# A change to a kernel

A Trainium2 kernel in Tile. Each change is traced through the code before it is run; then its result is given, and at the end why.

## The inputs

From the reference program:

~~~python
D_MODEL = 1024
BATCH = 1
SEQ = 1024
DEPTH = 1
CHUNK = 64
HEAD_DIM = 64
N_HEADS_A = 8
N_HEADS_B = 8
WIDTH_A = N_HEADS_A * HEAD_DIM
WIDTH_B = N_HEADS_B * HEAD_DIM
LEFT_CHUNKS = 8
BAND = (LEFT_CHUNKS + 1) * CHUNK
REL_CLIP = 256
N_REL = 2 * REL_CLIP + 1
SB_BLOCK = 128
D_FF = -(-8 * D_MODEL // (3 * 256)) * 256
IN_COLS = 3 * WIDTH_A + 3 * WIDTH_B + 2 * D_MODEL
DEEPNORM_ALPHA = (2 * DEPTH) ** 0.25
DEEPNORM_BETA = (8 * DEPTH) ** -0.25
LN_EPS = 1e-5
kernel_name = "hybrid_chunk_relbias_stickbreaking_deepnorm"
_drawn_inputs = setup_inputs
def setup_inputs(seed: int = 0) -> dict:
    key = jax.random.key(seed)
    ks = jax.random.split(key, 16)
    D = D_MODEL
    x = jax.random.normal(ks[0], (BATCH, SEQ, D), jnp.float32)
    w_in = jax.random.normal(ks[1], (DEPTH, D, IN_COLS), jnp.float32) * D ** -0.5
    col_scale = jnp.concatenate([
        jnp.ones((2 * WIDTH_A,)), jnp.full((WIDTH_A,), DEEPNORM_BETA),
        jnp.ones((2 * WIDTH_B,)), jnp.full((WIDTH_B,), DEEPNORM_BETA),
        jnp.ones((2 * D,))]).astype(jnp.float32)
    w_in = w_in * col_scale
    b_gate = 0.01 * jax.random.normal(ks[2], (DEPTH, 2 * D), jnp.float32)
    rel_bias = 0.1 * jax.random.normal(ks[3], (DEPTH, N_HEADS_A, N_REL), jnp.float32)
    w_proj_a = jax.random.normal(ks[4], (DEPTH, WIDTH_A, D), jnp.float32) * WIDTH_A ** -0.5
    w_proj_b = jax.random.normal(ks[5], (DEPTH, WIDTH_B, D), jnp.float32) * WIDTH_B ** -0.5
    w_out = jax.random.normal(ks[6], (DEPTH, D, D), jnp.float32) * (D ** -0.5 * DEEPNORM_BETA)
    ln1_g = 1.0 + 0.02 * jax.random.normal(ks[7], (DEPTH, D), jnp.float32)
    ln1_b = 0.02 * jax.random.normal(ks[8], (DEPTH, D), jnp.float32)
    w_ffn_in = jax.random.normal(ks[9], (DEPTH, D, 2 * D_FF), jnp.float32) * D ** -0.5
    w_ffn_out = jax.random.normal(ks[10], (DEPTH, D_FF, D), jnp.float32) * (D_FF ** -0.5 * DEEPNORM_BETA)
    ln2_g = 1.0 + 0.02 * jax.random.normal(ks[11], (DEPTH, D), jnp.float32)
    ln2_b = 0.02 * jax.random.normal(ks[12], (DEPTH, D), jnp.float32)
    return {"x": x, "w_in": w_in, "b_gate": b_gate, "rel_bias": rel_bias,
            "w_proj_a": w_proj_a, "w_proj_b": w_proj_b, "w_out": w_out,
            "ln1_g": ln1_g, "ln1_b": ln1_b, "w_ffn_in": w_ffn_in,
            "w_ffn_out": w_ffn_out, "ln2_g": ln2_g, "ln2_b": ln2_b}
def setup_inputs(seed=0):
    import zlib
    import numpy as np
    out = dict(_drawn_inputs(seed))
    spreads = {}
    factors = {'b_gate': 64.0,
     'rel_bias': 8.0,
     'w_proj_a': 3.309,
     'ln1_g': 2.749,
     'ln1_b': 2.86,
     'ln2_g': 7.991,
     'ln2_b': 8.159}
    for name, (base, spread) in spreads.items():
        noise = np.random.default_rng([zlib.crc32(name.encode()), seed]).standard_normal(out[name].shape)
        drawn = base * np.exp(spread * noise) if base else spread * noise
        out[name] = __import__('jax').numpy.asarray(drawn.astype(out[name].dtype))
    for name, factor in factors.items():
        out[name] = (out[name] * factor).astype(out[name].dtype)
    return out
~~~

## The kernel

This version passes the check below.

~~~python
from contextlib import ExitStack
import numpy as np
import concourse.bacc as _bacc
import concourse.bass as bass
import concourse.tile as tile
from concourse import bass_utils, mybir
from concourse.masks import make_identity
from concourse._compat import with_exitstack
F32 = mybir.dt.float32
F32R = mybir.dt.float32r
BF16 = mybir.dt.bfloat16
AF = mybir.ActivationFunctionType
ALU = mybir.AluOpType
PSUM = bass.MemoryType.PSUM
DRAM = bass.MemoryType.DRAM
P = 128
S = 1024
D = 1024
KT = D // P
DH = 64
N_PAIR = 4
N_REL = 513
D_FF = 2816
NF = D_FF // P
FG = 2
ALPHA = 2.0 ** 0.25
EPS = 1e-5
BIG = 1e30
HW = 512
BUFS = dict(xt=16, qs=3, kh=3, kl=2, v=6, bw=6, kp=3, pt=3, yt=1, wr=2, wh=3, wl=3)
@with_exitstack
def hybrid_trunk_kernel(ctx: ExitStack, tc, x, w_in, b_gate, rel_bias, w_proj_a,
                        w_proj_b, w_out, ln1_g, ln1_b, w_ffn_in, w_ffn_out,
                        ln2_g, ln2_b, out):
    nc = tc.nc
    big = ctx.enter_context(tc.tile_pool(name="big", bufs=1))
    cst = ctx.enter_context(tc.tile_pool(name="cst", bufs=1))
    sml = ctx.enter_context(tc.tile_pool(name="sml", bufs=4))
    ps = ctx.enter_context(tc.tile_pool(name="ps", bufs=1, space=PSUM))
    dr = ctx.enter_context(tc.tile_pool(name="dr", bufs=1, space=DRAM))
    def slot(tag, name, dtype=F32):
        return big.tile([P, 1024], dtype, tag=tag, name=name, bufs=BUFS[tag])
    PSB = dict(mm=2, sc=3, tr=2, pv=1)
    def bank(tag, name):
        return ps.tile([P, HW], F32, tag=tag, name=name, bufs=PSB[tag])
    ident = cst.tile([P, P], F32, name="ident")
    make_identity(nc, ident)
    identb = cst.tile([P, P], BF16, name="identb")
    make_identity(nc, identb)
    maskb = cst.tile([P, P], BF16, name="maskb")
    nc.gpsimd.memset(maskb, 0.0)
    nc.gpsimd.affine_select(maskb, maskb, pattern=[[1, P]], compare_op=ALU.is_gt,
                            fill=-BIG, base=0, channel_multiplier=-1)
    neghalf = cst.tile([P, 1], F32, name="neghalf")
    nc.gpsimd.memset(neghalf, -0.5)
    xh = [slot("xt", f"xh{k}", F32R) for k in range(KT)]
    xl = [slot("xt", f"xl{k}", F32R) for k in range(KT)]
    def split_psum(dst_h, dst_l, src):
        nc.scalar.copy(dst_h, src)
        nc.vector.tensor_tensor(dst_l, src, dst_h.bitcast(F32), ALU.subtract)
    def load_w(pieces, name, hi_eng, tags=("wh", "wl")):
        raw = slot("wr", f"wr_{name}")
        hi = slot(tags[0], f"wh_{name}", F32R)
        lo = slot(tags[1], f"wl_{name}", F32R)
        for off, n, src in pieces:
            dst = raw[:, off:off + n]
            if len(src.shape) == 3:
                dst = dst.rearrange("p (k c) -> p k c", k=src.shape[1])
            nc.sync.dma_start(dst, src)
        if hi_eng is nc.scalar:
            nc.scalar.copy(hi, raw)
        else:
            hi_eng.tensor_copy(hi, raw)
        nc.vector.tensor_tensor(lo, raw, hi.bitcast(F32), ALU.subtract)
        return hi, lo
    def w_cols(w, c0, n=P):
        return w[:, c0:c0 + n].rearrange("(k p) c -> p k c", p=P)
    xraw = []
    for t in range(KT):
        xr = slot("bw", f"xraw{t}")
        nc.sync.dma_start(xr, x[t * P:(t + 1) * P, :])
        xraw.append(xr)
        if t % 4 == 3:
            hf = t // 4
            for k in range(KT):
                tp = bank("tr", f"xt_ps{hf}_{k}")
                for j in range(4):
                    nc.tensor.transpose(tp[:, j * P:(j + 1) * P],
                                        xraw[4 * hf + j][:, k * P:(k + 1) * P], ident)
                cs = slice(hf * HW, (hf + 1) * HW)
                split_psum(xh[k][:, cs], xl[k][:, cs], tp)
    rel_sb = slot("kp", "rel_sb")[0:8, 0:896]
    rel_in = slot("kp", "rel_in")[0:8, 0:N_REL]
    nc.sync.dma_start(rel_in, rel_bias)
    nc.vector.tensor_copy(rel_sb[:, 383:896], rel_in[:, ::-1])
    nc.vector.tensor_copy(rel_sb[:, 0:383], rel_in[:, 512:513].to_broadcast([8, 383]))
    rel_dr = dr.tile([8, 896], F32, name="rel_dr")
    nc.sync.dma_start(rel_dr, rel_sb)
    bg_in = slot("pt", "bg_in")[0:16, 0:P]
    nc.sync.dma_start(bg_in, b_gate.rearrange("(c p) -> c p", p=P))
    bg = cst.tile([P, 16], F32, name="bg")
    bg_ps = bank("tr", "bg_ps")
    nc.tensor.transpose(bg_ps[:, 0:16], bg_in, ident[0:16, 0:16])
    nc.vector.tensor_copy(bg, bg_ps[:, 0:16])
    def mm3(acc, pairs):
        n = len(pairs)
        i = 0
        for lh, ll, rh, rl in pairs:
            nc.tensor.matmul(acc, lh, rh, start=(i == 0), stop=False)
            nc.tensor.matmul(acc, lh, rl, start=False, stop=False)
            i += 1
            nc.tensor.matmul(acc, ll, rh, start=False, stop=(i == n))
    def project_v(base, grp):
        w = []
        for j in range(2):
            src = w_in[j * HW:(j + 1) * HW, base + grp * 256:base + (grp + 1) * 256]
            w.append(load_w([(0, 1024, src.rearrange("(k p) c -> p k c", p=P))],
                            f"v{base}_{grp}_{j}", nc.gpsimd))
        vs = [slot("v", f"v{base}_{grp}_{h}", F32R).rearrange("p (t c) -> p t c", t=8)
              for h in range(4)]
        for tt in range(0, 8, 2):
            acc = bank("mm", f"vps{base}_{grp}_{tt}")
            for u in range(2):
                ts_ = slice((tt + u) * P, (tt + u + 1) * P)
                pr = []
                for k in range(KT):
                    cs = slice((k % 4) * 256, (k % 4 + 1) * 256)
                    pr.append((xh[k][:, ts_], xl[k][:, ts_], w[k // 4][0][:, cs], w[k // 4][1][:, cs]))
                mm3(acc[:, u * 256:(u + 1) * 256], pr)
            a3 = acc.rearrange("p (t c) -> p t c", t=2)
            for h in range(4):
                split_psum(vs[h][:, tt:tt + 2, 0:DH], vs[h][:, tt:tt + 2, DH:P],
                           a3[:, :, h * DH:(h + 1) * DH])
        return vs
    def project_qk(base, pair, sgn):
        qs = [slot("qs", f"qs{base}_{pair}_{h}", F32R) for h in range(2)]
        kh = [slot("kh", f"kh{base}_{pair}_{h}", F32R) for h in range(2)]
        kl = slot("kl", f"kl{base}_{pair}", F32R)
        scale = 0.125 * sgn
        for which in range(2):
            c0 = base + which * 512 + pair * P
            wh, wl = load_w([(0, 1024, w_cols(w_in, c0))], f"qk{c0}", nc.gpsimd)
            for hf in range(2):
                cs = slice(hf * HW, (hf + 1) * HW)
                acc = bank("mm", f"qkps{c0}_{hf}")
                mm3(acc, [(wh[:, k * P:(k + 1) * P], wl[:, k * P:(k + 1) * P],
                           xh[k][:, cs], xl[k][:, cs]) for k in range(KT)])
                for h in range(2):
                    r = slice(h * DH, (h + 1) * DH)
                    o = slice((1 - h) * DH, (2 - h) * DH)
                    if which == 0:
                        nc.scalar.activation(qs[h][r, cs], acc[r], AF.Copy, scale=scale)
                        nc.vector.scalar_tensor_tensor(
                            qs[h][o, cs], acc[r], scale, qs[h][r, cs].bitcast(F32),
                            ALU.mult, ALU.subtract)
                    else:
                        nc.scalar.copy(kh[h][r, cs], acc[r])
                        nc.scalar.copy(kh[h][o, cs], acc[r])
                        nc.vector.tensor_tensor(kl[r, cs], acc[r],
                                                kh[h][r, cs].bitcast(F32), ALU.subtract)
        return qs, kh, kl
    def scores(name, qs, kh, kl, h, b, c0, n, masked):
        r = slice(h * DH, (h + 1) * DH)
        qsl = slice(b * P, (b + 1) * P)
        ksl = slice(b * P + c0, b * P + c0 + n)
        sc = bank("sc", name)
        nc.tensor.matmul(sc[:, 0:n], qs[:, qsl], kh[:, ksl], start=True, stop=False)
        if masked:
            nc.tensor.matmul(sc[:, 0:P], identb, maskb, start=False, stop=False)
        nc.tensor.matmul(sc[:, 0:n], qs[r, qsl], kl[r, ksl], start=False, stop=True)
        return sc
    def weigh_values(name, wt, g, reach, v, yt, h):
        pv = bank("pv", f"pv_{name}")
        first = True
        q0 = 4 * g
        kbs = [kb for kb in range(q0, 8)]
        kbs.sort(key=lambda kb: (not (kb - reach <= q0 and kb >= q0 + 3), kb))
        for i, kb in enumerate(kbs):
            lo_q = max(q0, kb - reach)
            hi_q = min(q0 + 3, kb)
            n = (hi_q - lo_q + 1) * P
            tp = bank("tr", f"tp_{name}_{kb}")
            for qb in range(lo_q, hi_q + 1):
                nc.tensor.transpose(tp[:, (qb - lo_q) * P:(qb - lo_q + 1) * P],
                                    wt[qb - q0][:, (kb - qb) * P:(kb - qb + 1) * P], ident)
            pt = slot("pt", f"pt_{name}_{kb}", F32R)
            split_psum(pt[:, 0:n], pt[:, HW:HW + n], tp[:, 0:n])
            cs = slice((lo_q - q0) * P, (lo_q - q0) * P + n)
            last = i == len(kbs) - 1
            mms = [(pv[:, cs], v[:, kb, :], pt[:, 0:n]),
                   (pv[0:DH, cs], v[:, kb, 0:DH], pt[:, HW:HW + n])]
            for u, (o_, l_, r_) in enumerate(mms[::-1] if last else mms):
                nc.tensor.matmul(o_, l_, r_, start=first, stop=(last and u == 1))
                first = False
        r = slice(h * DH, (h + 1) * DH)
        gs = slice(g * HW, (g + 1) * HW)
        nc.scalar.copy(yt[r, gs], pv[DH:P])
        nc.vector.tensor_tensor(yt[r, gs], pv[0:DH], yt[r, gs], ALU.add)
    def attend_a(head, h, qs, kh, kl, v, yt):
        braw = slot("kp", f"braw{head}")
        src = rel_dr[head:head + 1, 0:640]
        nc.sync.dma_start(braw[:, 0:640],
                          bass.AP(tensor=src.tensor, offset=src.offset, ap=[[1, P], [1, 640]]))
        bias = slot("kp", f"bias{head}")
        nc.scalar.activation(bias[:, 0:640], braw[:, 0:640][:, ::-1],
                             AF.Copy, scale=-1.0)
        nc.gpsimd.memset(bias[0:DH, 576:640], BIG)
        nc.gpsimd.memset(bias[DH:P, 0:DH], BIG)
        for g in range(2):
            wt = []
            for b in range(4 * g, 4 * g + 4):
                nm = f"a{head}_{b}"
                w = min(5, 8 - b) * P
                s = slot("bw", f"s_{nm}")
                st = sml.tile([P, 4], F32, name=f"st_{nm}", tag="st", bufs=8)
                cuts = [(0, 320), (320, 320)] if w == 640 else [(0, w)]
                for i, (c0, n) in enumerate(cuts):
                    sc = scores(f"sc_{nm}_{i}", qs, kh, kl, h, b, c0, n, False)
                    nc.vector.tensor_tensor_reduce(
                        out=s[:, c0:c0 + n], in0=sc[:, 0:n], in1=bias[:, c0:c0 + n],
                        op0=ALU.add, op1=ALU.min, scale=1.0,
                        scalar=(3.0e38 if i == 0 else st[:, 0:1]), accum_out=st[:, i:i + 1])
                m = len(cuts) - 1
                nc.scalar.activation(s[:, 0:w], s[:, 0:w], AF.Exp, bias=st[:, m:m + 1],
                                     scale=-1.0, accum_out=st[:, 2:3])
                nc.vector.reciprocal(st[:, 3:4], st[:, 2:3])
                nc.vector.tensor_scalar(s[:, 0:w], s[:, 0:w], st[:, 3:4], None, ALU.mult)
                wt.append(s)
            weigh_values(f"a{head}_{g}", wt, g, 4, v, yt, h)
    def attend_b(head, h, qs, kh, kl, v, yt):
        for g in range(2):
            wt = []
            for b in range(4 * g, 4 * g + 4):
                nm = f"b{head}_{b}"
                w = (8 - b) * P
                be = slot("bw", f"be_{nm}")
                kp = slot("kp", f"kp_{nm}")
                for c0 in range(0, w, HW):
                    n = min(HW, w - c0)
                    sc = scores(f"sc_{nm}_{c0}", qs, kh, kl, h, b, c0, n, c0 == 0)
                    nc.scalar.activation(kp[:, c0:c0 + n], sc[:, 0:n], AF.Sigmoid, scale=-1.0)
                    nc.scalar.activation(be[:, c0:c0 + n], sc[:, 0:n], AF.Sigmoid)
                nc.vector.tensor_tensor_scan(kp[:, 0:w - 1], kp[:, 0:w - 1], kp[:, 0:w - 1],
                                             1.0, ALU.mult, ALU.bypass)
                nc.vector.tensor_tensor(be[:, 1:w], be[:, 1:w], kp[:, 0:w - 1], ALU.mult)
                wt.append(be)
            weigh_values(f"b{head}_{g}", wt, g, 8, v, yt, h)
    y_dr = [dr.tile([P, 1024], F32, name=f"y_dr{i}") for i in range(8)]
    for br in range(2):
        base = br * 1536
        vs = None
        for pair in range(N_PAIR):
            if pair % 2 == 0:
                vs = project_v(base + 1024, pair // 2)
            qs, kh, kl = project_qk(base, pair, -1.0 if br == 0 else 1.0)
            yt = slot("yt", f"yt{br}_{pair}")
            for h in range(2):
                (attend_a, attend_b)[br](2 * pair + h, h, qs[h], kh[h], kl,
                                         vs[(pair % 2) * 2 + h], yt)
            nc.sync.dma_start(y_dr[br * 4 + pair], yt)
    gtag = ["v", "v", "v", "v", "qs", "kh", "kl", "v", "v", "qs", "qs", "kh", "kh", "kl",
            "yt", "pt"]
    gates = []
    for c in range(8):
        for br in range(2):
            i = 2 * c + br
            c0 = 3072 + br * 1024 + c * P
            wh, wl = load_w([(0, 1024, w_cols(w_in, c0))], f"g{c0}", nc.gpsimd)
            gt = slot(gtag[i], f"gate{i}")
            for hf in range(2):
                cs = slice(hf * HW, (hf + 1) * HW)
                acc = bank("mm", f"gps{i}_{hf}")
                mm3(acc, [(wh[:, k * P:(k + 1) * P], wl[:, k * P:(k + 1) * P],
                           xh[k][:, cs], xl[k][:, cs]) for k in range(KT)])
                col = br * 8 + c
                nc.scalar.activation(gt[:, cs], acc, AF.Sigmoid, bias=bg[:, col:col + 1])
            gates.append(gt)
    ytag = ["bw"] * 6 + ["kp"] * 2 + ["xt"] * 8
    yh, yl = [], []
    for i in range(8):
        raw = slot("wr", f"yraw{i}")
        nc.sync.dma_start(raw, y_dr[i])
        hi = slot(ytag[2 * i], f"yh{i}", F32R)
        lo = slot(ytag[2 * i + 1], f"yl{i}", F32R)
        nc.scalar.copy(hi, raw)
        nc.vector.tensor_tensor(lo, raw, hi.bitcast(F32), ALU.subtract)
        yh.append(hi)
        yl.append(lo)
    mtag = ["xt"] * 8 + gtag[:8]
    mh, ml = [], []
    for c in range(8):
        src = [w.rearrange("(k p) c -> p k c", p=P)[:, :, c * P:(c + 1) * P]
               for w in (w_proj_a, w_proj_b)]
        wh, wl = load_w([(0, 512, src[0]), (512, 512, src[1])], f"y{c}", nc.gpsimd)
        hi = slot(mtag[2 * c], f"mh{c}", F32R)
        lo = slot(mtag[2 * c + 1], f"ml{c}", F32R)
        for hf in range(2):
            cs = slice(hf * HW, (hf + 1) * HW)
            g2 = []
            for br in range(2):
                acc = bank("sc", f"yps{c}_{hf}_{br}")
                mm3(acc, [(wh[:, k * P:(k + 1) * P], wl[:, k * P:(k + 1) * P],
                           yh[k][:, cs], yl[k][:, cs]) for k in range(4 * br, 4 * br + 4)])
                g = gates[2 * c + br][:, cs]
                nc.vector.tensor_tensor(g, acc, g, ALU.mult)
                g2.append(g)
            nc.gpsimd.tensor_tensor(g2[0], g2[0], g2[1], ALU.add)
            nc.scalar.copy(hi[:, cs], g2[0])
            nc.vector.tensor_tensor(lo[:, cs], g2[0], hi[:, cs].bitcast(F32), ALU.subtract)
        mh.append(hi)
        ml.append(lo)
    def bcast(src, name):
        t = slot("pt", name)
        nc.sync.dma_start(t, bass.AP(tensor=src.tensor, offset=src.offset, ap=[[0, P], [1, D]]))
        return t
    def layer_norm(t, g, b, name):
        st = sml.tile([P, 12], F32, name=f"bn_{name}", tag="bn")
        mv = sml.tile([P, 3], F32, name=f"mv_{name}", tag="mv")
        for hf in range(2):
            nc.vector.bn_stats(st[:, 6 * hf:6 * hf + 6], t[:, hf * HW:(hf + 1) * HW])
        nc.vector.bn_aggr(mv[:, 0:2], st)
        nc.vector.tensor_scalar(mv[:, 2:3], mv[:, 1:2], EPS, None, ALU.add)
        nc.gpsimd.tensor_tensor(mv[:, 2:3], mv[:, 2:3], neghalf, ALU.pow)
        nc.vector.scalar_tensor_tensor(t, t, mv[:, 0:1], g, ALU.subtract, ALU.mult)
        nc.vector.scalar_tensor_tensor(t, t, mv[:, 2:3], b, ALU.mult, ALU.add)
    acc_t = []
    for tt in range(8):
        a = slot(gtag[8 + tt], f"acc{tt}")
        nc.sync.dma_start(a, x[tt * P:(tt + 1) * P, :])
        acc_t.append(a)
    g1 = bcast(ln1_g, "ln1g")
    b1 = bcast(ln1_b, "ln1b")
    x1h, x1l = [None] * 8, [None] * 8
    wo_tags = [[("bw", "bw")] * 3 + [("kp", "kp")], [("xt", "xt")] * 4]
    x1tag = [("bw", "bw")] * 3 + [("kp", "kp")] + [("xt", "xt")] * 4
    for half_k in range(2):
        wo = [load_w([(0, 1024, w_out[(4 * half_k + j) * P:(4 * half_k + j + 1) * P, :])],
                     f"o{half_k}_{j}", nc.scalar, wo_tags[half_k][j]) for j in range(4)]
        for tt in range(8):
            ts_ = slice(tt * P, (tt + 1) * P)
            for hf in range(2):
                cs = slice(hf * HW, (hf + 1) * HW)
                acc = bank("mm" if hf == 0 else "sc", f"ops{half_k}_{tt}_{hf}")
                mm3(acc, [(mh[4 * half_k + j][:, ts_], ml[4 * half_k + j][:, ts_],
                           wo[j][0][:, cs], wo[j][1][:, cs]) for j in range(4)])
                nc.vector.scalar_tensor_tensor(
                    acc_t[tt][:, cs], acc_t[tt][:, cs], ALPHA if half_k == 0 else 1.0, acc,
                    ALU.mult, ALU.add)
            if half_k == 1:
                layer_norm(acc_t[tt], g1, b1, f"1_{tt}")
                if tt % 4 == 3:
                    hf = tt // 4
                    cs = slice(hf * HW, (hf + 1) * HW)
                    for k in range(KT):
                        if hf == 0:
                            x1h[k] = slot(x1tag[k][0], f"x1h{k}", F32R)
                            x1l[k] = slot(x1tag[k][1], f"x1l{k}", F32R)
                        tp = bank("tr", f"x1ps{hf}_{k}")
                        for j in range(4):
                            nc.tensor.transpose(tp[:, j * P:(j + 1) * P],
                                                acc_t[4 * hf + j][:, k * P:(k + 1) * P], ident)
                        split_psum(x1h[k][:, cs], x1l[k][:, cs], tp)
    g2_ = bcast(ln2_g, "ln2g")
    b2_ = bcast(ln2_b, "ln2b")
    htag = mtag[8:]
    for gi in range(NF // FG):
        hh, hl, wo = [], [], []
        for j in range(FG):
            f = gi * FG + j
            w_gu = [load_w([(0, 1024, w_cols(w_ffn_in, u * D_FF + f * P))], f"f{u}_{f}",
                           nc.scalar) for u in range(2)]
            hi = slot(htag[(4 * gi + 2 * j) % 8], f"hh{f}", F32R)
            lo = slot(htag[(4 * gi + 2 * j + 1) % 8], f"hl{f}", F32R)
            for hf in range(2):
                cs = slice(hf * HW, (hf + 1) * HW)
                pg = []
                for u in range(2):
                    acc = bank("sc", f"gu{f}_{hf}_{u}")
                    wh, wl = w_gu[u]
                    mm3(acc, [(wh[:, k * P:(k + 1) * P], wl[:, k * P:(k + 1) * P],
                               x1h[k][:, cs], x1l[k][:, cs]) for k in range(KT)])
                    pg.append(acc)
                tmp = slot("kp", f"h{f}_{hf}")[:, 0:HW]
                nc.scalar.activation(tmp, pg[0], AF.Silu)
                nc.vector.tensor_tensor(tmp, pg[1], tmp, ALU.mult)
                nc.scalar.copy(hi[:, cs], tmp)
                nc.vector.tensor_tensor(lo[:, cs], tmp, hi[:, cs].bitcast(F32), ALU.subtract)
            hh.append(hi)
            hl.append(lo)
            wo.append(load_w([(0, 1024, w_ffn_out[f * P:(f + 1) * P, :])], f"fo{f}",
                             nc.gpsimd, ("xt", "xt")))
        for tt in range(8):
            ts_ = slice(tt * P, (tt + 1) * P)
            for hf in range(2):
                cs = slice(hf * HW, (hf + 1) * HW)
                acc = bank("mm" if hf == 0 else "tr", f"fps{gi}_{tt}_{hf}")
                mm3(acc, [(hh[j][:, ts_], hl[j][:, ts_], wo[j][0][:, cs], wo[j][1][:, cs])
                          for j in range(FG)])
                if gi == 0:
                    nc.vector.scalar_tensor_tensor(acc_t[tt][:, cs], acc_t[tt][:, cs], ALPHA,
                                                   acc, ALU.mult, ALU.add)
                else:
                    nc.vector.tensor_tensor(acc_t[tt][:, cs], acc, acc_t[tt][:, cs], ALU.add)
            if gi == NF // FG - 1:
                layer_norm(acc_t[tt], g2_, b2_, f"2_{tt}")
                nc.sync.dma_start(out[tt * P:(tt + 1) * P, :], acc_t[tt])
def kernel(**inputs):
    arrs = {n: np.ascontiguousarray(np.asarray(a)) for n, a in inputs.items()}
    arrs["x"] = np.ascontiguousarray(arrs["x"][:, ::-1, :])
    nc = _bacc.Bacc("TRN2", target_bir_lowering=False, num_devices=1)
    ap = {n: nc.dram_tensor(f"in_{n}_dram", a.shape, mybir.dt.from_np(a.dtype),
                            kind="ExternalInput").ap() for n, a in arrs.items()}
    o = nc.dram_tensor("out_0_dram", arrs["x"].shape, F32, kind="ExternalOutput").ap()
    with tile.TileContext(nc) as tc:
        hybrid_trunk_kernel(tc, **{n: a[0] for n, a in ap.items()}, out=o[0])
    r = bass_utils.run_bass_kernel_spmd(
        nc, [{f"in_{n}_dram": a for n, a in arrs.items()}], core_ids=[0])
    return np.ascontiguousarray(r.results[0]["out_0_dram"][:, ::-1, :])
~~~

## The check

Each version is built for the chip and then run in the instruction-level simulator with its race detector on. The run must end, and the outputs must be finite and agree with the reference within bounds. A version can fail by a data race, a semaphore race, a deadlock, NaN or inf, wrong values, a read of memory that it has not written, or a refusal by the build. The simulator fills memory that was never written with NaN and refuses most reads of bytes that still belong to an earlier tile. Tile gives a tile its slot at its first write; tiles of one tag take their slots in the order in which the code first writes them, while other ready work may be reordered; a deadlock over slots is found when the kernel is built. The race detector takes semaphore waits and drains, with what follows from them, as order. Queue order serves between TensorE's matmuls and transposes, except in the row-tile case below; on another engine it does not order a compute instruction's write after an earlier compute instruction's read, whatever the distance. It also counts as data races, when nothing orders them, two engines on one PSUM bank and 32-partition quadrant, reads included; two matmuls from different row tiles of one tiling mode into one bank and quadrant; and two Pool instructions in which different Q7 cores both read or both write the same 16 partitions, the cores being counted from each operand's start partition. A wait on an engine's compute instruction covers its earlier compute instructions. Most reads of SBUF or PSUM bytes last written under another tensor's name are refused, padding included.

## Change 1, to the kernel above

~~~diff
--- before.py
+++ after.py
@@ -27,7 +27,8 @@
 EPS = 1e-5
 BIG = 1e30
 HW = 512
-BUFS = dict(xt=16, qs=3, kh=3, kl=2, v=6, bw=6, kp=3, pt=3, yt=1, wr=2, wh=3, wl=3)
+MPOOL = lambda c0, n: c0 > 0
+BUFS = dict(xt=16, qs=4, kh=4, kl=2, v=4, bw=6, kp=3, pt=3, yt=1, wr=2, wh=3, wl=3)
 @with_exitstack
 def hybrid_trunk_kernel(ctx: ExitStack, tc, x, w_in, b_gate, rel_bias, w_proj_a,
                         w_proj_b, w_out, ln1_g, ln1_b, w_ffn_in, w_ffn_out,
@@ -58,7 +59,7 @@
     def split_psum(dst_h, dst_l, src):
         nc.scalar.copy(dst_h, src)
         nc.vector.tensor_tensor(dst_l, src, dst_h.bitcast(F32), ALU.subtract)
-    def load_w(pieces, name, hi_eng, tags=("wh", "wl")):
+    def load_w(pieces, name, hi_eng, lo_eng, tags=("wh", "wl")):
         raw = slot("wr", f"wr_{name}")
         hi = slot(tags[0], f"wh_{name}", F32R)
         lo = slot(tags[1], f"wl_{name}", F32R)
@@ -70,25 +71,26 @@
         if hi_eng is nc.scalar:
             nc.scalar.copy(hi, raw)
         else:
-            hi_eng.tensor_copy(hi, raw)
-        nc.vector.tensor_tensor(lo, raw, hi.bitcast(F32), ALU.subtract)
+            hi_eng.tensor_scalar(hi, raw, 1.0, 0.0, ALU.mult, ALU.add)
+        lo_eng.tensor_tensor(lo, raw, hi.bitcast(F32), ALU.subtract)
         return hi, lo
     def w_cols(w, c0, n=P):
         return w[:, c0:c0 + n].rearrange("(k p) c -> p k c", p=P)
-    xraw = []
-    for t in range(KT):
-        xr = slot("bw", f"xraw{t}")
-        nc.sync.dma_start(xr, x[t * P:(t + 1) * P, :])
-        xraw.append(xr)
-        if t % 4 == 3:
-            hf = t // 4
-            for k in range(KT):
-                tp = bank("tr", f"xt_ps{hf}_{k}")
-                for j in range(4):
-                    nc.tensor.transpose(tp[:, j * P:(j + 1) * P],
-                                        xraw[4 * hf + j][:, k * P:(k + 1) * P], ident)
-                cs = slice(hf * HW, (hf + 1) * HW)
-                split_psum(xh[k][:, cs], xl[k][:, cs], tp)
+    def load_x(hf):
+        xraw = []
+        for j in range(4):
+            t = 4 * hf + j
+            xr = slot("bw", f"xraw{t}")
+            nc.sync.dma_start(xr, x[t * P:(t + 1) * P, :])
+            xraw.append(xr)
+        cs = slice(hf * HW, (hf + 1) * HW)
+        for k in range(KT):
+            tp = bank("tr", f"xt_ps{hf}_{k}")
+            for j in range(4):
+                nc.tensor.transpose(tp[:, j * P:(j + 1) * P],
+                                    xraw[j][:, k * P:(k + 1) * P], ident)
+            split_psum(xh[k][:, cs], xl[k][:, cs], tp)
+    load_x(0)
     rel_sb = slot("kp", "rel_sb")[0:8, 0:896]
     rel_in = slot("kp", "rel_in")[0:8, 0:N_REL]
     nc.sync.dma_start(rel_in, rel_bias)
@@ -110,27 +112,26 @@
             nc.tensor.matmul(acc, lh, rl, start=False, stop=False)
             i += 1
             nc.tensor.matmul(acc, ll, rh, start=False, stop=(i == n))
-    def project_v(base, grp):
-        w = []
-        for j in range(2):
-            src = w_in[j * HW:(j + 1) * HW, base + grp * 256:base + (grp + 1) * 256]
-            w.append(load_w([(0, 1024, src.rearrange("(k p) c -> p k c", p=P))],
-                            f"v{base}_{grp}_{j}", nc.gpsimd))
-        vs = [slot("v", f"v{base}_{grp}_{h}", F32R).rearrange("p (t c) -> p t c", t=8)
-              for h in range(4)]
-        for tt in range(0, 8, 2):
-            acc = bank("mm", f"vps{base}_{grp}_{tt}")
-            for u in range(2):
-                ts_ = slice((tt + u) * P, (tt + u + 1) * P)
-                pr = []
-                for k in range(KT):
-                    cs = slice((k % 4) * 256, (k % 4 + 1) * 256)
-                    pr.append((xh[k][:, ts_], xl[k][:, ts_], w[k // 4][0][:, cs], w[k // 4][1][:, cs]))
-                mm3(acc[:, u * 256:(u + 1) * 256], pr)
-            a3 = acc.rearrange("p (t c) -> p t c", t=2)
-            for h in range(4):
-                split_psum(vs[h][:, tt:tt + 2, 0:DH], vs[h][:, tt:tt + 2, DH:P],
-                           a3[:, :, h * DH:(h + 1) * DH])
+    def project_v(base, pair):
+        c0 = base + pair * P
+        wh, wl = load_w([(0, 1024, w_cols(w_in, c0))], f"v{c0}", nc.gpsimd, nc.vector)
+        vs = [slot("v", f"v{c0}_{h}", F32R).rearrange("p (t c) -> p t c", t=8)
+              for h in range(2)]
+        for hf in range(2):
+            cs = slice(hf * HW, (hf + 1) * HW)
+            acc = bank("mm", f"vps{c0}_{hf}")
+            mm3(acc, [(wh[:, k * P:(k + 1) * P], wl[:, k * P:(k + 1) * P],
+                       xh[k][:, cs], xl[k][:, cs]) for k in range(KT)])
+            vt = slot("pt", f"vt{c0}_{hf}")
+            nc.scalar.copy(vt[:, 0:HW], acc)
+            tp = bank("tr", f"vtp{c0}_{hf}")
+            for j in range(4):
+                nc.tensor.transpose(tp[:, j * P:(j + 1) * P], vt[:, j * P:(j + 1) * P], ident)
+            t3 = tp.rearrange("p (t c) -> p t c", t=4)
+            ts_ = slice(4 * hf, 4 * hf + 4)
+            for h in range(2):
+                split_psum(vs[h][:, ts_, 0:DH], vs[h][:, ts_, DH:P],
+                           t3[:, :, h * DH:(h + 1) * DH])
         return vs
     def project_qk(base, pair, sgn):
         qs = [slot("qs", f"qs{base}_{pair}_{h}", F32R) for h in range(2)]
@@ -139,7 +140,7 @@
         scale = 0.125 * sgn
         for which in range(2):
             c0 = base + which * 512 + pair * P
-            wh, wl = load_w([(0, 1024, w_cols(w_in, c0))], f"qk{c0}", nc.gpsimd)
+            wh, wl = load_w([(0, 1024, w_cols(w_in, c0))], f"qk{c0}", nc.gpsimd, nc.vector)
             for hf in range(2):
                 cs = slice(hf * HW, (hf + 1) * HW)
                 acc = bank("mm", f"qkps{c0}_{hf}")
@@ -174,7 +175,6 @@
         first = True
         q0 = 4 * g
         kbs = [kb for kb in range(q0, 8)]
-        kbs.sort(key=lambda kb: (not (kb - reach <= q0 and kb >= q0 + 3), kb))
         for i, kb in enumerate(kbs):
             lo_q = max(q0, kb - reach)
             hi_q = min(q0 + 3, kb)
@@ -190,7 +190,8 @@
             mms = [(pv[:, cs], v[:, kb, :], pt[:, 0:n]),
                    (pv[0:DH, cs], v[:, kb, 0:DH], pt[:, HW:HW + n])]
             for u, (o_, l_, r_) in enumerate(mms[::-1] if last else mms):
-                nc.tensor.matmul(o_, l_, r_, start=first, stop=(last and u == 1))
+                nc.tensor.matmul(o_, l_, r_, start=first, stop=(last and u == 1),
+                                 skip_group_check=True)
                 first = False
         r = slice(h * DH, (h + 1) * DH)
         gs = slice(g * HW, (g + 1) * HW)
@@ -224,7 +225,7 @@
                 nc.scalar.activation(s[:, 0:w], s[:, 0:w], AF.Exp, bias=st[:, m:m + 1],
                                      scale=-1.0, accum_out=st[:, 2:3])
                 nc.vector.reciprocal(st[:, 3:4], st[:, 2:3])
-                nc.vector.tensor_scalar(s[:, 0:w], s[:, 0:w], st[:, 3:4], None, ALU.mult)
+                nc.gpsimd.tensor_scalar(s[:, 0:w], s[:, 0:w], st[:, 3:4], 0.0, ALU.mult, ALU.add)
                 wt.append(s)
             weigh_values(f"a{head}_{g}", wt, g, 4, v, yt, h)
     def attend_b(head, h, qs, kh, kl, v, yt):
@@ -235,37 +236,54 @@
                 w = (8 - b) * P
                 be = slot("bw", f"be_{nm}")
                 kp = slot("kp", f"kp_{nm}")
-                for c0 in range(0, w, HW):
-                    n = min(HW, w - c0)
+                cuts = [(0, (4 - b) * P), ((4 - b) * P, HW)] if b < 4 else [(0, w)]
+                for c0, n in cuts:
                     sc = scores(f"sc_{nm}_{c0}", qs, kh, kl, h, b, c0, n, c0 == 0)
-                    nc.scalar.activation(kp[:, c0:c0 + n], sc[:, 0:n], AF.Sigmoid, scale=-1.0)
-                    nc.scalar.activation(be[:, c0:c0 + n], sc[:, 0:n], AF.Sigmoid)
-                nc.vector.tensor_tensor_scan(kp[:, 0:w - 1], kp[:, 0:w - 1], kp[:, 0:w - 1],
-                                             1.0, ALU.mult, ALU.bypass)
-                nc.vector.tensor_tensor(be[:, 1:w], be[:, 1:w], kp[:, 0:w - 1], ALU.mult)
+                    e = c0 + n
+                    nc.scalar.activation(kp[:, c0:e], sc[:, 0:n], AF.Sigmoid, scale=-1.0)
+                    nc.scalar.activation(be[:, c0:e], sc[:, 0:n], AF.Sigmoid)
+                    nc.vector.tensor_tensor_scan(
+                        kp[:, c0:e], kp[:, c0:e], kp[:, c0:e],
+                        1.0 if c0 == 0 else kp[:, c0 - 1:c0], ALU.mult, ALU.bypass)
+                    m0 = max(c0, 1)
+                    (nc.gpsimd if MPOOL(c0,n) else nc.vector).tensor_tensor(
+                        be[:, m0:e], be[:, m0:e], kp[:, m0 - 1:e - 1], ALU.mult)
                 wt.append(be)
             weigh_values(f"b{head}_{g}", wt, g, 8, v, yt, h)
     y_dr = [dr.tile([P, 1024], F32, name=f"y_dr{i}") for i in range(8)]
     for br in range(2):
         base = br * 1536
-        vs = None
         for pair in range(N_PAIR):
-            if pair % 2 == 0:
-                vs = project_v(base + 1024, pair // 2)
+            vs = project_v(base + 1024, pair)
+            if br == 0 and pair == 0:
+                load_x(1)
             qs, kh, kl = project_qk(base, pair, -1.0 if br == 0 else 1.0)
             yt = slot("yt", f"yt{br}_{pair}")
             for h in range(2):
                 (attend_a, attend_b)[br](2 * pair + h, h, qs[h], kh[h], kl,
-                                         vs[(pair % 2) * 2 + h], yt)
+                                         vs[h], yt)
             nc.sync.dma_start(y_dr[br * 4 + pair], yt)
-    gtag = ["v", "v", "v", "v", "qs", "kh", "kl", "v", "v", "qs", "qs", "kh", "kh", "kl",
+    ytag = ["bw"] * 6 + ["kp"] * 2 + ["xt"] * 8
+    yh, yl = [], []
+    def reload_y(i):
+        raw = slot(["kp", "pt", "pt"][i % 3], f"yraw{i}")
+        nc.sync.dma_start(raw, y_dr[i])
+        hi = slot(ytag[2 * i], f"yh{i}", F32R)
+        lo = slot(ytag[2 * i + 1], f"yl{i}", F32R)
+        nc.scalar.copy(hi, raw)
+        nc.vector.tensor_tensor(lo, raw, hi.bitcast(F32), ALU.subtract)
+        yh.append(hi)
+        yl.append(lo)
+    for i in range(4):
+        reload_y(i)
+    gtag = ["v", "v", "qs", "qs", "kh", "kh", "kl", "v", "qs", "kh", "v", "qs", "kh", "kl",
             "yt", "pt"]
     gates = []
     for c in range(8):
         for br in range(2):
             i = 2 * c + br
             c0 = 3072 + br * 1024 + c * P
-            wh, wl = load_w([(0, 1024, w_cols(w_in, c0))], f"g{c0}", nc.gpsimd)
+            wh, wl = load_w([(0, 1024, w_cols(w_in, c0))], f"g{c0}", nc.scalar, nc.vector)
             gt = slot(gtag[i], f"gate{i}")
             for hf in range(2):
                 cs = slice(hf * HW, (hf + 1) * HW)
@@ -275,23 +293,14 @@
                 col = br * 8 + c
                 nc.scalar.activation(gt[:, cs], acc, AF.Sigmoid, bias=bg[:, col:col + 1])
             gates.append(gt)
-    ytag = ["bw"] * 6 + ["kp"] * 2 + ["xt"] * 8
-    yh, yl = [], []
-    for i in range(8):
-        raw = slot("wr", f"yraw{i}")
-        nc.sync.dma_start(raw, y_dr[i])
-        hi = slot(ytag[2 * i], f"yh{i}", F32R)
-        lo = slot(ytag[2 * i + 1], f"yl{i}", F32R)
-        nc.scalar.copy(hi, raw)
-        nc.vector.tensor_tensor(lo, raw, hi.bitcast(F32), ALU.subtract)
-        yh.append(hi)
-        yl.append(lo)
+    for i in range(4, 8):
+        reload_y(i)
     mtag = ["xt"] * 8 + gtag[:8]
     mh, ml = [], []
     for c in range(8):
         src = [w.rearrange("(k p) c -> p k c", p=P)[:, :, c * P:(c + 1) * P]
                for w in (w_proj_a, w_proj_b)]
-        wh, wl = load_w([(0, 512, src[0]), (512, 512, src[1])], f"y{c}", nc.gpsimd)
+        wh, wl = load_w([(0, 512, src[0]), (512, 512, src[1])], f"y{c}", nc.scalar, nc.gpsimd)
         hi = slot(mtag[2 * c], f"mh{c}", F32R)
         lo = slot(mtag[2 * c + 1], f"ml{c}", F32R)
         for hf in range(2):
@@ -335,7 +344,7 @@
     x1tag = [("bw", "bw")] * 3 + [("kp", "kp")] + [("xt", "xt")] * 4
     for half_k in range(2):
         wo = [load_w([(0, 1024, w_out[(4 * half_k + j) * P:(4 * half_k + j + 1) * P, :])],
-                     f"o{half_k}_{j}", nc.scalar, wo_tags[half_k][j]) for j in range(4)]
+                     f"o{half_k}_{j}", nc.scalar, nc.gpsimd, wo_tags[half_k][j]) for j in range(4)]
         for tt in range(8):
             ts_ = slice(tt * P, (tt + 1) * P)
             for hf in range(2):
@@ -363,14 +372,14 @@
     g2_ = bcast(ln2_g, "ln2g")
     b2_ = bcast(ln2_b, "ln2b")
     htag = mtag[8:]
-    for gi in range(NF // FG):
+    groups = [(f, f + FG) for f in range(0, NF - 4, FG)] + [(NF - 4, NF)]
+    for gi, (f0, f1) in enumerate(groups):
         hh, hl, wo = [], [], []
-        for j in range(FG):
-            f = gi * FG + j
+        for f in range(f0, f1):
             w_gu = [load_w([(0, 1024, w_cols(w_ffn_in, u * D_FF + f * P))], f"f{u}_{f}",
-                           nc.scalar) for u in range(2)]
-            hi = slot(htag[(4 * gi + 2 * j) % 8], f"hh{f}", F32R)
-            lo = slot(htag[(4 * gi + 2 * j + 1) % 8], f"hl{f}", F32R)
+                           nc.scalar, nc.gpsimd) for u in range(2)]
+            hi = slot(htag[(2 * f) % 8], f"hh{f}", F32R)
+            lo = slot(htag[(2 * f + 1) % 8], f"hl{f}", F32R)
             for hf in range(2):
                 cs = slice(hf * HW, (hf + 1) * HW)
                 pg = []
@@ -388,20 +397,20 @@
             hh.append(hi)
             hl.append(lo)
             wo.append(load_w([(0, 1024, w_ffn_out[f * P:(f + 1) * P, :])], f"fo{f}",
-                             nc.gpsimd, ("xt", "xt")))
+                             nc.scalar, nc.gpsimd, ("xt", "xt")))
         for tt in range(8):
             ts_ = slice(tt * P, (tt + 1) * P)
             for hf in range(2):
                 cs = slice(hf * HW, (hf + 1) * HW)
                 acc = bank("mm" if hf == 0 else "tr", f"fps{gi}_{tt}_{hf}")
                 mm3(acc, [(hh[j][:, ts_], hl[j][:, ts_], wo[j][0][:, cs], wo[j][1][:, cs])
-                          for j in range(FG)])
+                          for j in range(f1 - f0)])
                 if gi == 0:
                     nc.vector.scalar_tensor_tensor(acc_t[tt][:, cs], acc_t[tt][:, cs], ALPHA,
                                                    acc, ALU.mult, ALU.add)
                 else:
                     nc.vector.tensor_tensor(acc_t[tt][:, cs], acc, acc_t[tt][:, cs], ALU.add)
-            if gi == NF // FG - 1:
+            if f1 == NF:
                 layer_norm(acc_t[tt], g2_, b2_, f"2_{tt}")
                 nc.sync.dma_start(out[tt * P:(tt + 1) * P, :], acc_t[tt])
 def kernel(**inputs):
~~~

### Trace

1. The diff, hunk by hunk.
 - `BUFS`: qs 3→4, kh 3→4, v 6→4; `MPOOL` is added.
 - `load_w`: gains `lo_eng`; the Pool rounding copy becomes `tensor_scalar`; the low part may run on Pool.
 - x load: the loop over 8 row blocks becomes `load_x(hf)`; only `load_x(0)` is called at the old place. It touches tags bw, tr, xt.
 - `project_v`: one pair per call, weights stationary, output transposed through a `pt` tile and a `tr` bank.
 - `weigh_values`: the sort is removed, `skip_group_check=True` added. Tag pv.
 - `attend_a`: the normalising multiply moves to Pool.
 - `attend_b`: new cuts, a chained scan, part of the multiply on Pool.
 - Main loop: `project_v` runs per pair; `load_x(1)` comes after the first one.
 - `reload_y`, `gtag`, raw tags and gate weight engines change.
 - FFN: groups of 2, the last one of 4.

2. Space. qs+kh+v was 3+3+6 = 12 slots and is now 4+4+4 = 12. No other count changes, so SBUF is unchanged.

3. `load_w` operands. Pool gets `hi_eng.tensor_scalar(hi, raw, 1.0, 0.0, ALU.mult, ALU.add)` and `lo_eng.tensor_tensor(lo, raw, hi.bitcast(F32), ALU.subtract)`. All operands are `big` tiles in SBUF. The Trainium skill's GPSIMD page bars only PSUM from that engine. hi is written before lo reads it, and Tile adds the wait. Closed.

4. The x load. Who writes the second half of `xh`? `load_x(0)` has `cs = slice(0, 512)`, and for k = 0..7 `split_psum(xh[k][:, cs], xl[k][:, cs], tp)` writes columns 0:512 only. These first writes give all 16 xt tiles their slots. Columns 512:1024 await `load_x(1)`.

5. Where does `load_x(1)` stand? In the main loop, for br = 0, pair = 0, the code reads:
 `vs = project_v(base + 1024, pair)`
 `if br == 0 and pair == 0:` `load_x(1)`.
 So the whole first call of `project_v` comes before it in the trace.

6. The first call by hand: c0 = 1024. Trip hf = 0: `cs` is 0:512 and the matmuls use `xh[k][:, 0:512]`, `xl[k][:, 0:512]`, which are written. Trip hf = 1: `cs` is 512:1024, and `mm3(acc, [(wh[...], wl[...], xh[k][:, cs], xl[k][:, cs]) for k in range(KT)])` takes `xh[0][:, 512:1024]` as the moving operand of its first matmul. Does anything printed before it write those bytes? `load_x(0)` does not; the relative-bias and gate-bias loads use kp and pt tiles; `load_w` uses wr, wh, wl. Nothing does.

7. Could the scheduler put `load_x(1)` first? Tile derives dependences from the order in which accesses are traced. With the read traced first, the later write of columns 512:1024 is a write after a read and must wait for the matmul. Reordering therefore cannot supply the data. The old `project_v` was traced after all eight row blocks had been transposed, so it had no such hole.

8. What do the bytes hold? The xt slots have had no earlier tile; these are the first 16 tiles of a 16-slot tag. So the bytes are never-written memory, holding NaN in the simulator, rather than another tile's data. Unread, NaN would be harmless, but here it goes into `acc`, then `vt`, `tp`, and `vs[h]` for token blocks 4 to 7 of heads 0 and 1. The read of unwritten memory comes before any non-finite product.

9. Could a build failure come earlier? Slots in the attention part: bw has 6, `load_x(0)` takes 4, and `load_x(1)` takes the 2 free ones plus two of xraw0..3 once their transposes have read them. Each pair needs 2 v, 2 qs, 2 kh and 1 kl, within 4, 4, 4, 2. `vt` passes through pt (3 slots) and is freed by its transposes. No cycle.

10. Slots from `reload_y` on. For i = 0..3, kp takes yraw0, yraw3, yh3, yl3: four tiles on 3 slots, with yraw0 released by the lo of i = 0. `gtag` uses v 4, qs 4, kh 4, kl 2, yt 1, pt 1, all within the counts. yraw4, 5, 7 use the two pt slots beside gate15, in turn. mh4, ml4 take v after gates 0 and 1 are consumed at c = 0. In the last FFN group (f = 18..21) the eight h tiles need v 3, qs 2, kh 2, kl 1, and acc tiles hold v 1, qs 2, kh 2, kl 1; these fit. Its 8 xt weight tiles fit beside the 8 xt tiles of x1. No deadlock.

11. `weigh_values` unsorted, g = 0. kb = 0 starts with `pv[:, 0:128]`, M = 128. The Trainium skill's PSUM page says a `first_mm` write clears the whole bank's bits in the written quadrants. Columns 128:512 are then clear, so kb = 1 adds in 0:128 and overwrites in 128:256, and so on to kb = 3. Each column block's first write covers all 128 partitions, as the order is reversed only at the last kb. Correct.

12. `attend_b` cuts. For b = 0 they are (0,512),(512,512); for b = 3, (0,128),(128,512); for b = 4, (0,512). The masked block has at least 128 columns. The second scan starts from `kp[:, c0 - 1:c0]`, written by the first. `be[:, m0:e]` reads `kp[:, m0-1:e-1]`, written. Pool operands are SBUF. Closed.

13. Weighing. The slot, PSUM and engine changes close. One fault remains and it holds on every schedule: trip hf = 1 of the first `project_v` reads `xh[k][:, 512:1024]` and `xl[k][:, 512:1024]` before `load_x(1)` writes them. The forecast is a failure as a read of never-written memory; a report of the NaN that follows from it is the nearest alternative.

Verdict before the run: it reads memory that it has not written, or goes out of bounds (chance of passing: 3 in 100).

### Result

The version read memory that it had not written, or went out of bounds.

~~~text
RuntimeError: Attempt to read data for sbuf tensor xh0_86 (id: 10) accessed memory that's uninitialized
~~~

## Trying a fix

Step 6 found it: `xh0` in the message is `xh[0]`, whose columns 512:1024 the first `project_v` reads on trip hf = 1. The suffix 86 and id 10 identify the tensor. The repair traces `load_x(1)` before that call.

~~~diff
--- before.py
+++ after.py
@@ -255,7 +255,7 @@
         base = br * 1536
         for pair in range(N_PAIR):
-            vs = project_v(base + 1024, pair)
             if br == 0 and pair == 0:
                 load_x(1)
+            vs = project_v(base + 1024, pair)
             qs, kh, kl = project_qk(base, pair, -1.0 if br == 0 else 1.0)
             yt = slot("yt", f"yt{br}_{pair}")
~~~

All 1024 columns of `xh` and `xl` are then written before any projection reads them. The x load stays split, with its second half behind the bias loads. `xraw4` to `xraw7` take the two free bw slots and two released ones, so no count changes. The risk left is a second fault in the new attention, reload or FFN parts that the early stop hid; a recount of their slots and PSUM writes finds none. Chance of passing: 88 in 100.

The patched version passed the check.

The run confirms that tracing `load_x(1)` before the first `project_v` cures the fault; it was not run on a chip. The rest of the change stands in this passing version, though no hunk was tested alone. Given up is the place of the first value-weight load and of trip hf = 0 ahead of `load_x(1)` in the trace. By the code, the call could also stand in `project_v` between its two trips, for that first call alone; that form was not run.

## Why change 1 failed

Tile orders conflicting accesses as the code traces them: a write traced after a read waits for that read, so scheduling cannot supply the data, and the check refuses a matmul's read of unwritten bytes. The original kernel transposed all eight row blocks before any `project_v`.

A chip (not run) would be harmed: the matmuls would take whatever those SBUF bytes held, making values for token blocks 4 to 7 of heads 0 and 1 wrong.

The trace in hindsight. Steps 5 to 7 decided it.

Step 11 works only g = 0, where "Each column block's first write covers all 128 partitions" holds; for g = 1, which it leaves out, it does not. There the list is kb = 4..7, and kb = 7, the last, first touches columns 384:512; the reversed order makes that first write `pv[0:DH, cs]`, 64 partitions. The sums still hold, because the Trainium skill's PSUM page gives bits per quadrant and the full write that follows overwrites the other two quadrants.

The patched version's pass bears out the conclusions of steps 9 to 12 in the simulator: the later slots, the unsorted accumulation and the chained scan stand there unchanged.

To carry over. When a load is split into halves and one is moved later, check every column slice read by the calls placed between the two halves, including the last trip of their loops.
